# Decode-side attention: PSUM bank assignment for the new-token scores and its waits, the softmax normalisation step, and per-phase semaphore allocation and clearing

A Trainium2 kernel in raw Bass, reviewed for correctness before it was run.

## The reference

~~~python
import jax
import jax.numpy as jnp
from jax import lax
D_MODEL = 1024
BATCH = 1
SEQ = 2048
DEPTH = 2
DEC_BATCH = 8
DEC_SEQ = 4
PAST_LEN = 2048
PAGE_SIZE = 128
FOX_HEAD_DIM = 128
FOX_HEADS = D_MODEL // FOX_HEAD_DIM
FOX_WIDTH = FOX_HEADS * FOX_HEAD_DIM
Q_BLOCK = 128
N_MEM = 256
X_HEADS = 4
X_HEAD_DIM = 128
X_WIDTH = X_HEADS * X_HEAD_DIM
POOL_WINDOWS = (2, 4, 8, 16)
POOL_GROUPS = len(POOL_WINDOWS)
POOL_WIDTH = D_MODEL
POOL_GC = POOL_WIDTH // POOL_GROUPS
POOL_HIST = max(POOL_WINDOWS) - 1
BRANCH_WIDTH = FOX_WIDTH + X_WIDTH
FOX_IN = 3 * FOX_WIDTH + FOX_HEADS + X_WIDTH + BRANCH_WIDTH
POOL_IN = POOL_WIDTH + X_WIDTH + BRANCH_WIDTH
EPS = 1e-6
kernel_name = 'hybrid_fox_pool_memxattn_step'
def rmsnorm(x, g):
    xf = x.astype(jnp.float32)
    r = lax.rsqrt(jnp.mean(xf * xf, axis=-1, keepdims=True) + EPS)
    return (xf * r * g.astype(jnp.float32)).astype(x.dtype)
def mem_kv(mem, g, w):
    kv = rmsnorm(mem, g) @ w
    b = mem.shape[0]
    k = kv[..., :X_WIDTH].reshape(b, N_MEM, X_HEADS, X_HEAD_DIM)
    v = kv[..., X_WIDTH:].reshape(b, N_MEM, X_HEADS, X_HEAD_DIM)
    return k, v
def mem_attend(xq, mk, mv):
    b, t, _ = xq.shape
    q = xq.reshape(b, t, X_HEADS, X_HEAD_DIM)
    s = jnp.einsum('bqhd,bmhd->bhqm', q, mk).astype(jnp.float32) * (X_HEAD_DIM ** -0.5)
    p = jax.nn.softmax(s, axis=-1).astype(mv.dtype)
    return jnp.einsum('bhqm,bmhd->bqhd', p, mv).reshape(b, t, X_WIDTH)
def gated_out(mix, xo, gate, w):
    return (jnp.concatenate([mix, xo], axis=-1) * jax.nn.silu(gate)) @ w
def split_fox(z, b_f):
    lead = z.shape[:-1]
    hs = (FOX_HEADS, FOX_HEAD_DIM)
    q = z[..., :FOX_WIDTH].reshape(lead + hs)
    k = z[..., FOX_WIDTH:2 * FOX_WIDTH].reshape(lead + hs)
    v = z[..., 2 * FOX_WIDTH:3 * FOX_WIDTH].reshape(lead + hs)
    o = 3 * FOX_WIDTH
    f = z[..., o:o + FOX_HEADS]
    o += FOX_HEADS
    xq = z[..., o:o + X_WIDTH]
    gate = z[..., o + X_WIDTH:]
    lf = jax.nn.log_sigmoid((f + b_f).astype(jnp.float32))
    return q, k, v, lf, xq, gate
def split_pool(z):
    return z[..., :POOL_WIDTH], z[..., POOL_WIDTH:POOL_WIDTH + X_WIDTH], z[..., POOL_WIDTH + X_WIDTH:]
def fox_prompt(q, k, v, lf):
    b, t, h, hd = q.shape
    nblk = t // Q_BLOCK
    c = jnp.cumsum(lf, axis=1)
    c_keys = c.transpose(0, 2, 1)
    qb = q.reshape(b, nblk, Q_BLOCK, h, hd).transpose(1, 0, 2, 3, 4)
    cb = c.reshape(b, nblk, Q_BLOCK, h).transpose(1, 0, 3, 2)
    kpos = jnp.arange(t)
    scale = hd ** -0.5
    def one_block(args):
        i, q_i, c_i = args
        s = jnp.einsum('bqhd,bkhd->bhqk', q_i, k).astype(jnp.float32) * scale
        s = s + (c_i[..., :, None] - c_keys[:, :, None, :])
        qpos = i * Q_BLOCK + jnp.arange(Q_BLOCK)
        s = jnp.where(kpos[None, :] <= qpos[:, None], s, -jnp.inf)
        p = jax.nn.softmax(s, axis=-1).astype(v.dtype)
        return jnp.einsum('bhqk,bkhd->bqhd', p, v)
    out = lax.map(one_block, (jnp.arange(nblk), qb, cb))
    return out.transpose(1, 0, 2, 3, 4).reshape(b, t, h * hd)
def fox_sample(q, k_new, v_new, lf_new, k_past, v_past, lf_past):
    db, tn, h, hd = q.shape
    scale = hd ** -0.5
    c_new = jnp.cumsum(lf_new, axis=1).transpose(0, 2, 1)
    suf = jnp.flip(jnp.cumsum(jnp.flip(lf_past, 1), axis=1), 1) - lf_past
    suf = suf.transpose(0, 2, 1)
    s_past = jnp.einsum('bqhd,bkhd->bhqk', q, k_past).astype(jnp.float32) * scale
    s_past = s_past + suf[:, :, None, :] + c_new[:, :, :, None]
    s_new = jnp.einsum('bqhd,bkhd->bhqk', q, k_new).astype(jnp.float32) * scale
    s_new = s_new + (c_new[:, :, :, None] - c_new[:, :, None, :])
    tril = jnp.arange(tn)[None, :] <= jnp.arange(tn)[:, None]
    s_new = jnp.where(tril, s_new, -jnp.inf)
    p = jax.nn.softmax(jnp.concatenate([s_past, s_new], axis=-1), axis=-1).astype(v_new.dtype)
    n_past = k_past.shape[1]
    out = (jnp.einsum('bhqk,bkhd->bqhd', p[..., :n_past], v_past)
           + jnp.einsum('bhqk,bkhd->bqhd', p[..., n_past:], v_new))
    return out.reshape(db, tn, h * hd)
def multiscale_pool(u_ext, pos, w_group, scale):
    b, n, c = u_ext.shape
    t = n - POOL_HIST
    s = jnp.cumsum(u_ext.astype(jnp.float32), axis=1)
    s0 = jnp.concatenate([jnp.zeros((b, 1, c), jnp.float32), s], axis=1)
    end = s0[:, 1 + POOL_HIST:]
    outs = []
    for g, w in enumerate(POOL_WINDOWS):
        sl = slice(g * POOL_GC, (g + 1) * POOL_GC)
        start = s0[:, 1 + POOL_HIST - w:1 + POOL_HIST - w + t, sl]
        cnt = jnp.minimum(w, pos + 1).astype(jnp.float32)[None, :, None]
        outs.append((end[..., sl] - start) / cnt)
    pooled = jnp.concatenate(outs, axis=-1)
    d = (pooled - u_ext[:, POOL_HIST:].astype(jnp.float32)).astype(u_ext.dtype)
    y = jnp.einsum('btgc,gcd->btgd', d.reshape(b, t, POOL_GROUPS, POOL_GC), w_group)
    return y.reshape(b, t, c) * scale
def setup_inputs(seed: int = 0) -> dict:
    key = jax.random.key(seed)
    ks = jax.random.split(key, 20)
    f32 = jnp.float32
    n_pages = PAST_LEN // PAGE_SIZE
    n_used = DEC_BATCH * n_pages
    n_pool = n_used + (n_used + 3) // 4
    def nrm(k, shape, s=1.0):
        return s * jax.random.normal(k, shape, f32)
    page_table = jax.random.permutation(ks[9], n_pool)[:n_used].reshape(DEC_BATCH, n_pages).astype(jnp.int32)
    return {
        'x_prompt': nrm(ks[0], (BATCH, SEQ, D_MODEL)),
        'x_sample': nrm(ks[1], (DEC_BATCH, DEC_SEQ, D_MODEL)),
        'mem_prompt': nrm(ks[2], (BATCH, N_MEM, D_MODEL)),
        'cache_fox_k': nrm(ks[3], (n_pool, PAGE_SIZE, FOX_HEADS, FOX_HEAD_DIM)),
        'cache_fox_v': nrm(ks[4], (n_pool, PAGE_SIZE, FOX_HEADS, FOX_HEAD_DIM)),
        'cache_fox_logf': jax.nn.log_sigmoid(nrm(ks[5], (n_pool, PAGE_SIZE, FOX_HEADS)) + 4.0),
        'cache_mem_k': nrm(ks[6], (DEPTH, DEC_BATCH, N_MEM, X_HEADS, X_HEAD_DIM)),
        'cache_mem_v': nrm(ks[7], (DEPTH, DEC_BATCH, N_MEM, X_HEADS, X_HEAD_DIM)),
        'state_pool': nrm(ks[8], (DEC_BATCH, POOL_HIST, POOL_WIDTH)),
        'page_table': page_table,
        'norm_pre': 1.0 + nrm(ks[10], (DEPTH, D_MODEL), 0.1),
        'norm_post': 1.0 + nrm(ks[11], (DEPTH, D_MODEL), 0.1),
        'mem_norm': 1.0 + nrm(ks[12], (DEPTH, D_MODEL), 0.1),
        'w_mem_kv': nrm(ks[13], (DEPTH, D_MODEL, 2 * X_WIDTH), D_MODEL ** -0.5),
        'fox_w_in': nrm(ks[14], (D_MODEL, FOX_IN), D_MODEL ** -0.5),
        'fox_b_f': nrm(ks[15], (FOX_HEADS,), 0.01),
        'pool_w_in': nrm(ks[16], (D_MODEL, POOL_IN), D_MODEL ** -0.5),
        'pool_w_group': nrm(ks[17], (POOL_GROUPS, POOL_GC, POOL_GC), POOL_GC ** -0.5),
        'pool_scale': 1.0 + nrm(ks[18], (POOL_WIDTH,), 0.1),
        'w_out': nrm(ks[19], (DEPTH, BRANCH_WIDTH, D_MODEL), BRANCH_WIDTH ** -0.5),
    }
def reference(x_prompt, x_sample, mem_prompt, cache_fox_k, cache_fox_v, cache_fox_logf, cache_mem_k, cache_mem_v, state_pool, page_table, norm_pre, norm_post, mem_norm, w_mem_kv, fox_w_in, fox_b_f, pool_w_in, pool_w_group, pool_scale, w_out):
    b, t, _ = x_prompt.shape
    db, tn, _ = x_sample.shape
    n_past = page_table.shape[1] * PAGE_SIZE
    y_p, y_s = x_prompt, x_sample
    mem_k_list, mem_v_list = [], []
    for l in range(DEPTH):
        h_p = rmsnorm(y_p, norm_pre[l])
        h_s = rmsnorm(y_s, norm_pre[l])
        mk_p, mv_p = mem_kv(mem_prompt, mem_norm[l], w_mem_kv[l])
        mem_k_list.append(mk_p)
        mem_v_list.append(mv_p)
        mk_s, mv_s = cache_mem_k[l], cache_mem_v[l]
        if l % 2 == 0:
            q, k, v, lf, xq_p, g_p = split_fox(h_p @ fox_w_in, fox_b_f)
            mix_p = fox_prompt(q, k, v, lf)
            fox_k_p = k.reshape(b * t // PAGE_SIZE, PAGE_SIZE, FOX_HEADS, FOX_HEAD_DIM)
            fox_v_p = v.reshape(b * t // PAGE_SIZE, PAGE_SIZE, FOX_HEADS, FOX_HEAD_DIM)
            fox_lf_p = lf.reshape(b * t // PAGE_SIZE, PAGE_SIZE, FOX_HEADS)
            qs, ks_, vs, lfs, xq_s, g_s = split_fox(h_s @ fox_w_in, fox_b_f)
            k_past = cache_fox_k[page_table].reshape(db, n_past, FOX_HEADS, FOX_HEAD_DIM).astype(ks_.dtype)
            v_past = cache_fox_v[page_table].reshape(db, n_past, FOX_HEADS, FOX_HEAD_DIM).astype(vs.dtype)
            lf_past = cache_fox_logf[page_table].reshape(db, n_past, FOX_HEADS).astype(jnp.float32)
            mix_s = fox_sample(qs, ks_, vs, lfs, k_past, v_past, lf_past)
            fox_k_s, fox_v_s, fox_lf_s = ks_, vs, lfs
        else:
            u_p, xq_p, g_p = split_pool(h_p @ pool_w_in)
            u_ext_p = jnp.concatenate([jnp.zeros((b, POOL_HIST, POOL_WIDTH), u_p.dtype), u_p], axis=1)
            mix_p = multiscale_pool(u_ext_p, jnp.arange(t, dtype=jnp.int32), pool_w_group, pool_scale)
            pool_state_p = u_ext_p[:, -POOL_HIST:]
            u_s, xq_s, g_s = split_pool(h_s @ pool_w_in)
            u_ext_s = jnp.concatenate([state_pool.astype(u_s.dtype), u_s], axis=1)
            mix_s = multiscale_pool(u_ext_s, n_past + jnp.arange(tn, dtype=jnp.int32), pool_w_group, pool_scale)
            pool_state_s = u_ext_s[:, -POOL_HIST:]
        y_p = y_p + rmsnorm(gated_out(mix_p, mem_attend(xq_p, mk_p, mv_p), g_p, w_out[l]), norm_post[l])
        y_s = y_s + rmsnorm(gated_out(mix_s, mem_attend(xq_s, mk_s, mv_s), g_s, w_out[l]), norm_post[l])
    mem_k_p = jnp.stack(mem_k_list)
    mem_v_p = jnp.stack(mem_v_list)
    return (y_p, y_s, fox_k_p, fox_v_p, fox_lf_p, fox_k_s, fox_v_s, fox_lf_s, mem_k_p, mem_v_p, pool_state_p, pool_state_s)
_drawn_inputs = setup_inputs
def setup_inputs(seed=0):
    import zlib
    import numpy as np
    out = dict(_drawn_inputs(seed))
    spreads = {}
    factors = {'fox_b_f': 21.467}
    for name, (base, spread) in spreads.items():
        noise = np.random.default_rng([zlib.crc32(name.encode()), seed]).standard_normal(out[name].shape)
        drawn = base * np.exp(spread * noise) if base else spread * noise
        out[name] = jnp.asarray(drawn.astype(out[name].dtype))
    for name, factor in factors.items():
        out[name] = (out[name] * factor).astype(out[name].dtype)
    return out
~~~

## The kernel before

This version deadlocked:

~~~text
DeadlockException: Deadlock detected!
simulate(): machine quiescent with 7 timeline(s) still parked — deadlock:
  core 0 I-13731: parked on SemWait { wait: SyncWait { sync_type: semaphore, id: 213, ant_name: Some("scores_ready_sf"), wait_mode: sem_ge_reg, wait_value: None, wait_reg: Some("SP_tmp_4397") }, receive_overhead_ns: 0 }
  core 0 I-13877: parked on SemWait { wait: SyncWait { sync_type: semaphore, id: 223, ant_name: Some("v_lo_done_sf"), wait_mode: sem_ge_reg, wait_value: None, wait_reg: Some("Pool_tmp_5413") }, receive_overhead_ns: 8 }
  core 0 I-13895: parked on SemWait { wait: SyncWait { sync_type: semaphore, id: 227, ant_name: Some("mixed_sf"), wait_mode: sem_ge_reg, wait_value: None, wait_reg: Some("PE_PE_bodies_fori_5779_i_snap_5782") }, receive_overhead_ns: 12 }
  core 0 I-7077: parked on SemWait { wait: SyncWait { sync_type: semaphore, id: 224, ant_name: Some("pv_done_sf"), wait_mode: sem_ge_reg, wait_value: None, wait_reg: Some("Activation_tmp_7074") }, receive_overhead_ns: 8 }
  core 0 I-7079: parked on DeviceAcquire { device: Engine { engine: Activation, component: WAIT_STAGE }, role: OTHER, parts: DeviceParts { mask: 65535, mode: 0 } }
  core 0 I-7608: parked on SemWait { wait: SyncWait { sync_type: semaphore, id: 222, ant_name: Some("v_hi_done_sf"), wait_mode: sem_ge_reg, wait_value: None, wait_reg: Some("DVE_tmp_7605") }, receive_overhead_ns: 7 }
[cut]
~~~

Parts that the change does not touch are left out, as marked.

~~~python
from contextlib import ExitStack
import concourse.bass as bass
from concourse import mybir
from concourse.alu_op_type import AluOpType as ALU
F32 = mybir.dt.float32
F32R = mybir.dt.float32r
BF16 = mybir.dt.bfloat16
I32 = mybir.dt.int32
ACT = mybir.ActivationFunctionType
AX = mybir.AxisListType
ds = bass.ds
P = 128
D = 1024
KT = D // P
SEQ = 2048
NQ = SEQ // P
DB, TN = 8, 4
NS = DB * TN
TOK = SEQ + NS
CH = 5
CW = TOK // CH
FH, XH, HD = 8, 4, 128
XW = XH * HD
BW = D + XW
NM = 256
PAGES = 16
EPS = 1e-6
SCALE = float(HD) ** -0.5
NEG = -1e30
LOWEST = -3e38
HIST = 15
class Core:
    def __init__(self, nc, stack, tag):
        self.nc, self.stack, self.tag = nc, stack, tag
    def sb(self, name, shape, dt=F32):
        return self.stack.enter_context(self.nc.sbuf_tensor(f"{name}_{self.tag}", shape, dt))
    def sem(self, name):
        return self.stack.enter_context(self.nc.semaphore(f"{name}_{self.tag}"))
def make_constants(nc, stack, banks):
    g = Core(nc, stack, "const")
    ident = g.sb("ident", [P, P])
    ones = g.sb("ones", [P, P])
    ident_b = g.sb("ident_b", [P, P], BF16)
    mask_b = g.sb("mask_b", [P, P], BF16)
    with ExitStack() as s:
        c = Core(nc, s, "mk")
        made = c.sem("const_made")
        block = s.enter_context(nc.Block())
        @block.gpsimd
        def _(pool):
            nc.gpsimd.memset(ident[:, :], 0.0).then_inc(made, 1)
            nc.gpsimd.memset(ident_b[:, :], 0.0).then_inc(made, 1)
            nc.gpsimd.memset(mask_b[:, :], 0.0).then_inc(made, 1)
            nc.gpsimd.memset(ones[:, :], 1.0).then_inc(made, 1)
            pool.wait_ge(made, 4)
            for t in (ident, ident_b):
# ... lines 57 to 62 left out
def norm_transpose(nc, tag, const, banks, tiles, gain, hT_hi, hT_lo):
# ... lines 64 to 66 left out
    with ExitStack() as s:
# ... lines 68 to 128 left out
        def _(dve):
# ... lines 130 to 132 left out
            def body(pair, t0, tl):
                n, rows = len(tl), tl[-1][1]
                dve.wait_ge(sq_done, t0 + n)
                nc.vector.tensor_scalar(ms[0:rows, 0:n], ss[0:rows, 0:n], 1.0 / D, EPS, ALU.mult,
                                        ALU.add).then_inc(ms_done, 1)
                dve.wait_ge(rt_done, pair + 1)
                nc.vector.reciprocal(ri[0:rows, 0:n], rt[0:rows, 0:n]).then_inc(ri_done, 1)
                dve.wait_ge(ri_done, pair + 1)
                for u, rows, col, src in tl:
                    dve.wait_ge(tr_done, 2 * (t0 + u))
                    nc.vector.scalar_tensor_tensor(xn[0:rows, u, :], x[0:rows, u, :], ri[0:rows, u:u + 1],
                                                   g_bc[0:rows, :], ALU.mult, ALU.mult).then_inc(xn_done, 1)
                for u, rows, col, src in tl:
                    for j in range(2):
# ... lines 147 to 264 left out
def forget_gates(nc, const, banks, fT, logf_cache, page_table, lf_prompt, lf_sample, cT, sufT, cnew, cnew_q):
    ident, ones = const["ident"], const["ones"]
    NPG = DB * PAGES
    with ExitStack() as s:
# ... lines 269 to 330 left out
        def _(act):
# ... lines 332 to 336 left out
            for n in range(4):
                act.wait_ge(ct_d, n + 1)
                nc.scalar.copy(c_row[:, n * 512:(n + 1) * 512], banks[n][0:FH, :]).then_inc(row_d, 1)
            for n in range(4):
                act.wait_ge(suf_d, n + 1)
                nc.scalar.copy(suf_row[:, n * 512:(n + 1) * 512], banks[4 + n % 2][0:DB * FH, :]).then_inc(row_d, 1)
        @block.vector
        def _(dve):
# ... lines 345 to 363 left out
            Z = NQ // 2
# ... lines 365 to 380 left out
        def _(pe):
# ... lines 382 to 389 left out
            Z = NQ // 2
# ... lines 391 to 406 left out
def fox_attention(nc, const, banks, zT, cT, bT, k_out, v_out):
    ident, ones, ident_b, mask_b = (const[n] for n in ("ident", "ones", "ident_b", "mask_b"))
    NCH = NQ // 4
    pieces = [(q + 4) // 4 for q in range(NQ)]
    first = [sum(pieces[:q]) for q in range(NQ + 1)]
    NP = first[NQ]
    TG = 8
    S_BANKS, T_BANKS = banks[0:4], banks[4:6]
    O_BANK, R_BANK = banks[6], banks[7]
    NB = 4
    LAG = 2
    with ExitStack() as s:
# ... lines 419 to 473 left out
        def _(pool):
            with pool.Fori(0, FH) as h:
                for j in range(NCH):
                    pool.wait_ge(rr_d, NCH * h + j + 1)
                    pool.wait_ge(r_done, NCH * h + j)
                    nc.gpsimd.tensor_tensor(dg[:, :, :], ident[:, :].unsqueeze(1).broadcast_to([P, 4, P]),
                                            rr[:, j % 2, :].unsqueeze(2).broadcast_to([P, 4, P]), ALU.mult).then_inc(dg_d, 1)
                    pool.wait_ge(mix_d, NCH * h + j + 2)
                    pool.dma_start(bT[ds(h * P, P), 512 * j:512 * (j + 1)], mix[:, j % 2, :]).then_inc(mix_out[j % 2], 16)
# ... lines 483 to 550 left out
        def _(act):
            with act.Fori(0, FH) as h:
                act.wait_ge(s_done, NP * h)
                act.wait_ge(q_in, 16 * (h + 1))
                nc.scalar.activation(q_hi[:, :], q_raw[:, :], ACT.Copy, scale=SCALE).then_inc(hi_d, 1)
                act.wait_ge(k_in, 16 * (h + 1))
                nc.scalar.activation(k_hi[:, :], k_raw[:, :], ACT.Copy).then_inc(hi_d, 1)
                for g in range(TG):
                    act.wait_ge(kvt, TG * h + g + 1)
                    n = g % 4
                    act.wait_ge(tok_out[n], 16 * (2 * h + g // 4))
                    if g < 4:
                        act.wait_ge(vlo, 4 * h)
                    nc.scalar.copy(tok[:, n, :, :], T_BANKS[g % 2][:, :].rearrange("p (n d) -> p n d", n=4)).then_inc(kve, 1)
                    act.wait_ge(kve, TG * h + g + 1)
                    dst = (k_out if g < 4 else v_out)[4 * n:4 * n + 4, :, ds(h, 1), :]
# ... lines 567 to 653 left out
def memory_kv(nc, tag, const, banks, mem, gain, w, k_out, v_out):
    NT = NM // P
    with ExitStack() as outer:
# ... lines 657 to 659 left out
        with ExitStack() as s:
# ... lines 661 to 680 left out
            def _(dve):
                for k in range(KT):
                    dve.wait_ge(w_in[k % 2], 16 * (k // 2 + 1))
                    nc.vector.tensor_copy(w_hi[:, k, :], raw[:, k % 2, :]).then_inc(hi_d, 1)
                    dve.wait_ge(hi_d, k + 1)
                    nc.vector.tensor_tensor(w_lo[:, k, :], raw[:, k % 2, :], w_hi[:, k, :].bitcast(F32),
                                            ALU.subtract).then_inc(lo_d, 1)
# ... lines 688 to 702 left out
            def _(act):
                for n in range(2 * NT):
                    act.wait_ge(mm, n + 1)
                    nc.scalar.copy(kv[:, n // 2, n % 2, :], banks[n][:, :]).then_inc(ev, 1)
def memory_attention(nc, tag, const, banks, zT, xq_row, gate_row, bT, k_mem, v_mem):
    ident, ones = const["ident"], const["ones"]
    NT = NM // P
    NCH, NPR = NQ // 4, NQ // 2
    S_BANKS, T_BANKS, O_BANKS, R_BANK, K_BANK = banks[0:2], banks[2:4], banks[4:6], banks[6], banks[7]
    with ExitStack() as s:
# ... lines 713 to 746 left out
        def _(pool):
            with pool.Fori(0, XH) as h:
                for j in range(NCH):
                    pool.wait_ge(rr_d, NCH * h + j + 1)
                    pool.wait_ge(r_done, NCH * h + j)
                    nc.gpsimd.tensor_tensor(dg[:, :, :], ident[:, :].unsqueeze(1).broadcast_to([P, 4, P]),
                                            rr[:, j % 2, :].unsqueeze(2).broadcast_to([P, 4, P]), ALU.mult).then_inc(dg_d, 1)
                    pool.wait_ge(mix_d, NCH * h + j + 2)
                    pool.dma_start(bT[ds(D + h * P, P), 512 * j:512 * (j + 1)], mix[:, j % 2, :]).then_inc(mix_out[j % 2], 16)
# ... lines 756 to 817 left out
        def _(act):
            act.sem_inc(p_done, 2)
            for n in range(XH // 2):
                act.wait_ge(kt_d, n + 1)
                nc.scalar.copy(k_hi[:, 2 * n:2 * n + 2, :], K_BANK[:, :].rearrange("p (a m) -> p a m", a=2)).then_inc(khi_d, 1)
            with act.Fori(0, XH) as h:
                for n in range(NPR + 2):
                    if n < NPR:
# ... lines 826 to 830 left out
                        for a in range(2):
# ... lines 832 to 834 left out
                            nc.scalar.activation(pr[:, n % 2, a, :], S_BANKS[n % 2][:, a * NM:(a + 1) * NM], ACT.Exp,
                                                 bias=nm[:, n % 2, a:a + 1],
                                                 accum_out=rs[:, n // 2 % 2, n % 2 * 2 + a:n % 2 * 2 + a + 1]).then_inc(p_done, 1)
                    if 1 <= n <= NPR:
                        m = n - 1
# ... lines 840 to 845 left out
        def _(dve):
# ... lines 847 to 859 left out
            with dve.Fori(0, XH) as h:
# ... lines 861 to 866 left out
                for n in range(NPR + 2):
                    if n < NPR:
                        if n % 2 == 0:
                            j = n // 2
                            dve.wait_ge(qhi_d, NCH * h + j + 1)
                            nc.vector.scalar_tensor_tensor(q_lo[:, j % 2, :], q_raw[:, j % 2, :], SCALE,
                                                           q_hi[:, j % 2, :].bitcast(F32), ALU.mult, ALU.subtract).then_inc(qlo_d, 1)
                        dve.wait_ge(s_done, NPR * h + n + 3)
                        dve.wait_ge(p_done, 2 * (NPR * h + n))
                        nc.vector.tensor_reduce(nm[:, n % 2, :], S_BANKS[n % 2][:, :].rearrange("p (a m) -> p a m", a=2),
                                                axis=AX.X, op=ALU.max, negate=True).then_inc(nm_d, 1)
                    if 1 <= n <= NPR:
# ... lines 879 to 883 left out
                        if m % 2 == 1:
                            dve.wait_ge(p_done, 2 * (NPR * h + m) + 4)
                            nc.vector.reciprocal(rr[:, m // 2 % 2, :], rs[:, m // 2 % 2, :]).then_inc(rr_d, 1)
                    if n >= 3 and n % 2 == 1:
                        j = (n - 3) // 2
                        jj = NCH * h + j
                        dve.wait_ge(r_done, jj + 1)
                        dve.wait_ge(g_in[j % 2], 16 * (NCH // 2 * h + j // 2 + 1))
                        nc.vector.tensor_tensor(gate[:, j % 2, :], gate[:, j % 2, :], R_BANK[:, :], ALU.mult).then_inc(gr_d, 1)
                        dve.wait_ge(gr_d, jj + 1)
                        dve.wait_ge(o_done, jj + 3)
                        dve.wait_ge(mix_out[j % 2], 16 * (NCH // 2 * h + j // 2))
                        nc.vector.tensor_tensor(mix[:, j % 2, :], gate[:, j % 2, :], O_BANKS[j % 2][:, :], ALU.mult).then_inc(mix_d, 1)
def output_projection(nc, tag, banks, bT, w, gain, x_prompt, x_sample, y_prompt, y_sample):
    NK = BW // P
    with ExitStack() as s:
# ... lines 900 to 916 left out
        T = NQ + 1
# ... lines 918 to 975 left out
        def _(dve):
# ... lines 977 to 994 left out
            def body(pair, u, t, rows, col, xs, ys):
# ... lines 996 to 999 left out
                dve.wait_ge(sq_d, 2 * t + 2)
                nc.vector.tensor_tensor(st[0:rows, u, 0:1], ss[0:rows, u, 0:1], ss[0:rows, u, 1:2], ALU.add).then_inc(ms_d, 1)
                dve.wait_ge(ms_d, 2 * t + 1)
                nc.vector.tensor_scalar(st[0:rows, u, 1:2], st[0:rows, u, 0:1], 1.0 / D, EPS, ALU.mult, ALU.add).then_inc(ms_d, 1)
                dve.wait_ge(rt_d, t + 1)
                nc.vector.reciprocal(st[0:rows, u, 3:4], st[0:rows, u, 2:3]).then_inc(ri_d, 1)
                dve.wait_ge(ri_d, t + 1)
                for half in range(2):
                    cols = slice(half * 512, (half + 1) * 512)
                    nc.vector.scalar_tensor_tensor(y[0:rows, u, cols], banks[2 * u + half][0:rows, :], st[0:rows, u, 3:4],
                                                   g_bc[0:rows, cols], ALU.mult, ALU.mult).then_inc(yn_d, 1)
                dve.wait_ge(yn_d, 2 * t + 6)
                dve.wait_ge(x_in[u], 16 * (pair + 1))
                nc.vector.tensor_tensor(y[0:rows, u, :], y[0:rows, u, :], x[0:rows, u, :], ALU.add).then_inc(yx_d, 1)
            def split_next(pair, t):
                split(pair + 1, 0, t + 1, NS_OR_P)
            NS_OR_P = P
# ... lines 1017 to 1020 left out
            NS_OR_P = NS
# ... lines 1022 to 1024 left out
def sample_attention(nc, tag, const, banks, zT, q_row, gate_row, mix_row, bT, heads, pages, k_page, v_page,
# ... lines 1026 to 1028 left out
    R = heads * TN
    LO = 32
    GP = 2
    NG = pages // GP
    NB = 2 if NG > 1 else 1
    TB = heads // 4
    KS = min(4, pages)
    NV = pages + (1 if fox else 0)
    NSC = NG + (1 if fox else 0)
    HW = heads * HD
    W = pages * P
    WP = NV * P
    S_BANKS, T_BANKS, O_BANKS, PT_BANK, X_BANK = banks[0:2], banks[2:4], banks[4:6], banks[6], banks[7]
    with ExitStack() as s:
# ... lines 1043 to 1090 left out
        NPT = 2 if fox else 1
# ... lines 1092 to 1099 left out
        def _(sp):
# ... lines 1101 to 1114 left out
            def body(bk, bv):
                if bk is None:
                    return
                if fox:
                    sp.wait_ge(sc_d, NSC * bk)
                    sp.dma_start(suf[0:R, :], sufT[ds(bk * R, R), :]).then_inc(suf_in, 16)
                for p in range(pages):
# ... lines 1122 to 1124 left out
            bodies(sp, body)
            sp.wait_ge(m_d, DB)
            sp.dma_start(bT[mix_row:mix_row + HW, cols].rearrange("(h p) n -> p h n", p=P), out_all[:, :, :]).then_inc(out_d, 16)
            sp.wait_ge(out_d, 16)
        @block.gpsimd
        def _(pool):
# ... lines 1131 to 1138 left out
            nc.gpsimd.memset(pT[:, :, :].bitcast(F32), 0.0).then_inc(zero_d, 1)
            nc.gpsimd.memset(pb[:, :], 0.0).then_inc(zero_d, 1)
            if fox:
                pool.wait_ge(tabv_in, 16)
# ... lines 1143 to 1160 left out
        def _(pe):
            pe.sem_inc(kt_d, TB * KS)
            pe.sem_inc(s_done, NB)
            pe.sem_inc(pv_d, NV)
            pe.wait_ge(zero_d, 4 if fox else 3)
            pe.wait_ge(eye_d, 1)
            if fox:
                pe.wait_ge(kn_d, 2)
            def body(bk, bv):
                for gt, gs, gv in order():
# ... lines 1171 to 1175 left out
                                pe.wait_ge(ktl_d, TB * pages * bk + i + 1)
                                for h in range(4):
                                    last = nc.tensor.transpose(T_BANKS[i % 2][:, h * P:(h + 1) * P],
                                                               k_raw[:, p % KS, (4 * n + h) * P:(4 * n + h + 1) * P], ident[:, :])
                                last.then_inc(kt_d, 1)
                    if bk is not None and gs is not None:
                        if gs == 0:
                            pe.wait_ge(qx_d, 2 * bk + 2)
                        pe.wait_ge(ktl_d, TB * (pages * bk + (gs + 1) * GP) + 2)
                        pe.wait_ge(hi_d, NSC * bk + gs + 1)
                        pe.wait_ge(low_d, NSC * bk + gs - NB + 1 if gs >= NB else NSC * bk)
                        out = S_BANKS[gs % NB][:, 0:GP * P]
                        for h in range(heads):
                            q = qx[:, h * P:(h + 1) * P]
                            nc.tensor.matmul(out, q, kT_hi[:, gs % NB, h, :], start=(h == 0), stop=False)
                            last = nc.tensor.matmul(out, q, kT_lo[:, gs % NB, h, :], start=False, stop=(h == heads - 1))
                        last.then_inc(s_done, 1)
                        if fox and gs == NG - 1:
                            pe.wait_ge(m_d, bk)
                            out = X_BANK[:, 0:TN]
                            for h in range(heads):
                                q = qx[:, h * P:(h + 1) * P]
                                nc.tensor.matmul(out, q, kn_hi[:, h, ds(TN * bk, TN)], start=(h == 0), stop=False)
                                last = nc.tensor.matmul(out, q, kn_lo[:, h, ds(TN * bk, TN)], start=False, stop=(h == heads - 1))
                            last.then_inc(s_done, 1)
                    if bv is not None and gv is not None:
                        if gv == 0:
                            pe.wait_ge(pn_d, bv + 1)
                            for p in range(NV):
                                if p == 0:
                                    pe.wait_ge(ptl_d, NPT * bv)
                                if p == 16:
                                    pe.wait_ge(low_d, NSC * (bv + 1))
                                    pe.wait_ge(hi_d, NSC * (bv + 1) + NB)
                                bank = PT_BANK[:, p * LO:(p + 1) * LO] if p < 16 else X_BANK[:, 0:LO]
                                if p in (0, 16):
                                    pe.sem_inc(p_seen, 1)
                                last = nc.tensor.transpose(bank[:, 0:R], pb[0:R, p * P:(p + 1) * P], ident[0:R, 0:R])
                                if p in (min(NV, 16) - 1, 16):
                                    last.then_inc(pt_d, 1)
                            pe.wait_ge(ptl_d, NPT * bv + NPT)
                            pe.wait_ge(o_d, TB * bv)
                        for p in v_pages(gv):
                            pe.wait_ge(vl_d, NV + NV * bv + p + 1)
                            for n in range(TB):
                                out = O_BANKS[n][:, :]
                                vs = slice(n * 512, (n + 1) * 512)
                                nc.tensor.matmul(out, pT[:, p, :], v_hi[:, p % 2, vs], start=(p == 0), stop=False)
                                last = nc.tensor.matmul(out, pT[:, p, :], v_lo[:, p % 2, vs], start=False, stop=(p == NV - 1))
                            last.then_inc(pv_d, 1)
                    if bv is not None and gv == NG - 1:
                        pe.wait_ge(o_d, TB * bv + TB)
                        if fox and bk is not None:
                            pe.wait_ge(hi_d, NSC * (bk + 1) + NB)
                            pe.wait_ge(low_d, NSC * (bk + 1))
                        for h in range(heads):
                            last = nc.tensor.matmul(X_BANK[:, h * LO:(h + 1) * LO], o_sb[:, h * P:(h + 1) * P], eye2[:, :],
                                                    start=True, stop=True)
                        last.then_inc(x_d, 1)
            bodies(pe, body)
        @block.scalar
        def _(act):
            act.wait_ge(set_in, 32)
            nc.scalar.activation(qs_hi[:, :, :], q_raw[:, :, :], ACT.Copy, scale=SCALE).then_inc(set_d, 1)
            act.wait_ge(zero_d, 4 if fox else 3)
            def body(bk, bv):
                for gt, gs, gv in order():
                    if bk is not None and gt is not None:
                        for p in range(gt * GP, (gt + 1) * GP):
                            for n in range(TB):
                                i = TB * p + n
                                act.wait_ge(kt_d, TB * KS + TB * pages * bk + i + 1)
                                act.wait_ge(s_done, NSC * bk + gt + 1 if gt < NB else NSC * bk + gt + 1)
                                nc.scalar.copy(kT_hi[:, gt % NB, 4 * n:4 * n + 4, (p % GP) * P:(p % GP + 1) * P],
                                               T_BANKS[i % 2][:, :].rearrange("p (h n) -> p h n", h=4)).then_inc(kth_d, 1)
                    if bv is not None and gv is not None:
                        if gv == 0:
                            act.wait_ge(pt_d, NPT * bv + 1)
                            act.wait_ge(pv_d, NV * bv + NV)
                            n = min(NV, 16)
                            nc.scalar.copy(pT[:, 0:n, 0:R], PT_BANK[:, 0:n * LO].rearrange("p (n r) -> p n r", r=LO)[:, :, 0:R]).then_inc(pth_d, 1)
                            if fox:
                                act.wait_ge(pt_d, NPT * bv + 2)
                                nc.scalar.copy(pT[:, 16, 0:R], X_BANK[:, 0:R]).then_inc(pth_d, 1)
                        for p in v_pages(gv):
                            if p < pages:
                                act.wait_ge(v_in[p], 16 * (bv + 1))
                            else:
                                act.wait_ge(vn_in, 16 * (bv + 1))
                            prev = p - 2 if p >= 2 else (NV - 1 if NV % 2 == 1 and p == 0 else NV - 2 if NV % 2 == 1 or p == 0 else NV - 1) - NV
                            act.wait_ge(pv_d, NV + NV * bv + prev + 1)
                            nc.scalar.copy(v_hi[:, p % 2, :], v_raw[:, p, :]).then_inc(vh_d, 1)
                    if bk is not None and gs is not None:
                        act.wait_ge(s_done, NB + NSC * bk + gs + 1)
                        act.wait_ge(sc_d, NSC * bk + gs)
                        nc.scalar.copy(low[0:R, :], S_BANKS[gs % NB][LO:LO + R, 0:GP * P]).then_inc(low_d, 1)
                        if fox and gs == NG - 1:
                            act.wait_ge(s_done, NB + NSC * bk + NSC)
                            nc.scalar.copy(low_n[0:R, :], X_BANK[LO:LO + R, 0:TN]).then_inc(low_d, 1)
                    if bv is not None and gv == NG - 1:
                        for n in range(TB):
                            act.wait_ge(pv_d, NV + NV * bv + NV)
                            act.wait_ge(x_d, bv)
                            nc.scalar.copy(o_sb[:, n * 512:(n + 1) * 512], O_BANKS[n][0:2 * LO, :]).then_inc(o_d, 1)
                    if bk is not None and gs == NG - 1:
                        act.wait_ge(nm_d, bk + 1)
                        act.wait_ge(pt_d, NPT * bk)
                        w = W + (TN if fox else 0)
                        nc.scalar.activation(pb[0:R, 0:w], sc[0:R, 0:w], ACT.Exp, bias=nm[0:R, :],
                                             accum_out=rs[0:R, :]).then_inc(p_d, 1)
            bodies(act, body)
        @block.vector
        def _(dve):
            dve.sem_inc(ktl_d, 2)
            dve.sem_inc(hi_d, NB)
            dve.sem_inc(vl_d, NV)
            nc.vector.tensor_add(eye2[:, :], ident[0:2 * LO, 0:LO], ident[0:2 * LO, LO:2 * LO]).then_inc(eye_d, 1)
            dve.wait_ge(set_d, 1)
            dve.wait_ge(zero_d, 4 if fox else 3)
            nc.vector.scalar_tensor_tensor(qs_lo[:, :, :], q_raw[:, :, :], SCALE, qs_hi[:, :, :].bitcast(F32), ALU.mult,
                                           ALU.subtract).then_inc(set_d, 1)
            if fox:
                dve.wait_ge(kn_in, 16 * (1 + 3 * heads))
                nc.vector.tensor_copy(kn_hi[:, :, :], kn_raw[:, :, :]).then_inc(kn_d, 1)
                dve.wait_ge(kn_d, 1)
                nc.vector.tensor_tensor(kn_lo[:, :, :], kn_raw[:, :, :], kn_hi[:, :, :].bitcast(F32), ALU.subtract).then_inc(kn_d, 1)
                nc.vector.tensor_tensor(c_bias[:, :, :], c_qry[:, :].unsqueeze(2).broadcast_to([R, DB, TN]),
                                        c_key[:, :, :], ALU.subtract).then_inc(bias_d, 1)
                dve.wait_ge(bias_d, 1)
                nc.vector.tensor_tensor(c_bias[:, :, :], c_bias[:, :, :], mask[:, :].unsqueeze(1).broadcast_to([R, DB, TN]),
                                        ALU.add).then_inc(bias_d, 1)
                dve.wait_ge(bias_d, 2)
            dve.wait_ge(set_d, 2)
            dve.wait_ge(set_in, 32)
            def diag(t, off):
                return t[:, off:off + heads * (P + TN)].rearrange("p (h x) -> p h x", x=P + TN)[:, :, 0:TN]
            def body(bk, bv):
                if bk is not None:
                    dve.wait_ge(s_done, NB + NSC * bk)
                    nc.vector.tensor_copy(diag(qx, 0), qs_hi[:, :, ds(TN * bk, TN)].bitcast(F32)).then_inc(qx_d, 1)
                    nc.vector.tensor_copy(diag(qx, LO), qs_lo[:, :, ds(TN * bk, TN)].bitcast(F32)).then_inc(qx_d, 1)
                for gt, gs, gv in order():
                    if bv is not None and gt == 0 or bk is None and gs == 0:
                        if bk is None or gt == 0:
                            dve.wait_ge(p_d, bv + 1)
                            nc.vector.reciprocal(rr[0:R, :], rs[0:R, :]).then_inc(rr_d, 1)
                            dve.wait_ge(rr_d, bv + 1)
                            w = W + (TN if fox else 0)
                            nc.vector.tensor_scalar(pb[0:R, 0:w], pb[0:R, 0:w], rr[0:R, :], None, ALU.mult).then_inc(pn_d, 1)
                    if bk is not None and gt is not None:
                        for p in range(gt * GP, (gt + 1) * GP):
                            for n in range(TB):
                                i = TB * p + n
                                at = (slice(None), gt % NB, slice(4 * n, 4 * n + 4), slice((p % GP) * P, (p % GP + 1) * P))
                                dve.wait_ge(kth_d, TB * pages * bk + i + 1)
                                nc.vector.tensor_tensor(kT_lo[at], T_BANKS[i % 2][:, :].rearrange("p (h n) -> p h n", h=4),
                                                        kT_hi[at].bitcast(F32), ALU.subtract).then_inc(ktl_d, 1)
                    if bv is not None and gv is not None:
                        if gv == 0:
                            n = min(NV, 16)
                            dve.wait_ge(pth_d, NPT * bv + 1)
                            nc.vector.tensor_tensor(pT[:, 0:n, LO:LO + R],
                                                    PT_BANK[:, 0:n * LO].rearrange("p (n r) -> p n r", r=LO)[:, :, 0:R],
                                                    pT[:, 0:n, 0:R].bitcast(F32), ALU.subtract).then_inc(ptl_d, 1)
                            if fox:
                                dve.wait_ge(pth_d, NPT * bv + 2)
                                nc.vector.tensor_tensor(pT[:, 16, LO:LO + R], X_BANK[:, 0:R], pT[:, 16, 0:R].bitcast(F32),
                                                        ALU.subtract).then_inc(ptl_d, 1)
                        for p in v_pages(gv):
                            dve.wait_ge(vh_d, NV * bv + p + 1)
                            nc.vector.tensor_tensor(v_lo[:, p % 2, :], v_raw[:, p, :], v_hi[:, p % 2, :].bitcast(F32),
                                                    ALU.subtract).then_inc(vl_d, 1)
                    if bk is not None and gs is not None:
# ... lines 1349 to 1351 left out
                        if gs == 0:
                            dve.wait_ge(p_d, bk)
                        if fox:
                            dve.wait_ge(suf_in, 16 * (bk + 1))
                            dve.wait_ge(s_done, NB + NSC * bk + gs + 1)
                            nc.vector.scalar_tensor_tensor(dst, suf[0:R, k0:k0 + GP * P], c_qry[:, ds(bk, 1)], src,
                                                           ALU.add, ALU.add).then_inc(hi_d, 1)
                            dve.wait_ge(hi_d, NB + NSC * bk + gs + 1)
                            dve.wait_ge(low_d, NSC * bk + gs + 1)
                            nc.vector.tensor_tensor(dst, dst, low[0:R, :], ALU.add).then_inc(sc_d, 1)
                        else:
                            dve.wait_ge(low_d, NSC * bk + gs + 1)
                            nc.vector.tensor_tensor(dst, src, low[0:R, :], ALU.add).then_inc(hi_d, 1)
                            dve.wait_ge(hi_d, NB + NSC * bk + gs + 1)
                            dve.sem_inc(sc_d, 1)
                        if fox and gs == NG - 1:
                            dst = sc[0:R, W:W + TN]
                            dve.wait_ge(s_done, NB + NSC * bk + NSC)
                            nc.vector.tensor_tensor(dst, c_bias[:, ds(bk, 1), :].rearrange("r o t -> r (o t)"),
                                                    X_BANK[0:R, 0:TN], ALU.add).then_inc(hi_d, 1)
                            dve.wait_ge(hi_d, NB + NSC * bk + NSC)
                            dve.wait_ge(low_d, NSC * bk + NSC)
                            nc.vector.tensor_tensor(dst, dst, low_n[0:R, :], ALU.add).then_inc(sc_d, 1)
                        if gs == NG - 1:
                            dve.wait_ge(sc_d, NSC * bk + NSC)
                            nc.vector.tensor_reduce(nm[0:R, :], sc[0:R, :], axis=AX.X, op=ALU.max, negate=True).then_inc(nm_d, 1)
                    if bv is not None and gv == NG - 1:
                        dve.wait_ge(x_d, bv + 1)
                        at = (slice(None), slice(None), ds(TN * bv, TN))
                        own = X_BANK[:, 0:heads * (LO + TN)].rearrange("p (h x) -> p h x", x=LO + TN)[:, :, 0:TN]
                        nc.vector.tensor_tensor(out_all[at], own, g_all[at], ALU.mult).then_inc(m_d, 1)
            bodies(dve, body)
def pool_mixing(nc, const, banks, zT, state, w_group, scale, bT, state_prompt, state_sample):
    ident = const["ident"]
    G, CT = 4, 2
    Z = 16
    EXT = HIST + TN
    TAIL = TOK - (SEQ - HIST)
    with ExitStack() as s:
# ... lines 1391 to 1437 left out
        def _(pool):
# ... lines 1439 to 1445 left out
            for g in range(G):
                pool.wait_ge(u_in[g % 2], 16 * (g // 2 + 1))
                src = u[:, g % 2, 1, :]
                for n in range(levels[g]):
# ... lines 1450 to 1453 left out
                    dst = acc[n % 2][:, 1, :]
                    nc.gpsimd.tensor_tensor(dst[:, Z:], src[:, Z:], src[:, Z - 2 ** n:Z + SEQ - 2 ** n], ALU.add).then_inc(sum_p, 1)
                    src = dst
        @block.vector
        def _(dve):
# ... lines 1459 to 1473 left out
            for g in range(G):
# ... lines 1475 to 1477 left out
                for n in range(levels[g]):
# ... lines 1479 to 1482 left out
                    dst = acc[n % 2][:, 0, :]
                    nc.vector.tensor_tensor(dst[:, Z:], src[:, Z:], src[:, Z - sh:Z + SEQ - sh], ALU.add).then_inc(sum_v, 1)
                    src = dst
                    lo = 2 * sh - 1
                    for ct in range(CT):
                        nc.vector.tensor_tensor(exa[n % 2][:, ct, :, lo:], exs[:, ct, :, lo:], exs[:, ct, :, lo - sh:EXT - sh], ALU.add).then_inc(ex_d, 1)
                    n_ex += CT
                    exs = exa[n % 2][:, :, :, :]
# ... lines 1491 to 1504 left out
                head = last[:, :, Z:Z + w]
                nc.vector.tensor_tensor(dd[:, :, 0:w], head, inv[:, 0:w].unsqueeze(1).broadcast_to([P, CT, w]), ALU.mult).then_inc(d_d, 1)
                dve.wait_ge(d_d, 4 * g + 3)
                nc.vector.tensor_tensor(dd[:, :, 0:w], dd[:, :, 0:w], u[:, g % 2, :, Z:Z + w], ALU.subtract).then_inc(d_d, 1)
# ... lines 1509 to 1511 left out
                for i in range(CT * CH):
# ... lines 1513 to 1517 left out
                    nc.vector.scalar_tensor_tensor(mix[at], banks[ch][:, 0:CW], sc_col[:, CT * g + ct:CT * g + ct + 1],
                                                   gate[at], ALU.mult, ALU.mult).then_inc(mx_d, 1)
        @block.tensor
        def _(pe):
# ... lines 1522 to 1550 left out
        def _(act):
            for n in range(2):
                act.wait_ge(tt_d, n + 1)
                nc.scalar.copy(tail_t[:, n * 512:(n + 1) * 512], banks[5 if n == 0 else 0][0:TAIL, :]).then_inc(tc_d, 1)
            for g in range(G):
                act.wait_ge(d_d, 4 * g + 4)
                if g:
                    act.wait_ge(y_d, CT * CH * g)
                nc.scalar.copy(d_hi[:, :, :], dd[:, :, :]).then_inc(dh_d, 1)
                act.wait_ge(mx_d, CT * CH * (g + 1))
                r0 = g * CT * P
# ... lines 1562 to 1564 left out
def decoder_step(nc, ins, outs):
# ... lines 1566 to 1572 left out
    def scratch(name, shape):
        return nc.dram_tensor(name, shape, F32, kind="Internal").ap()
# ... lines 1575 to 1580 left out
    with ExitStack() as s:
        banks = [s.enter_context(nc.psum_tensor(f"bank{i}", [P, 512], F32)) for i in range(8)]
# ... lines 1583 to 1590 left out
        with ExitStack() as s0:
            fT = s0.enter_context(nc.sbuf_tensor("fT", [FH, TOK], F32))
            with ExitStack() as s1:
                hi, lo = (s1.enter_context(nc.sbuf_tensor(f"h0{n}", [P, KT, TOK], F32R)) for n in ("hi", "lo"))
# ... lines 1595 to 1611 left out
        with ExitStack() as s1:
            hi, lo = (s1.enter_context(nc.sbuf_tensor(f"h1{n}", [P, KT, TOK], F32R)) for n in ("hi", "lo"))
# ... lines 1614 to 1620 left out
def sample_kv_out(nc, const, banks, zT, k_out, v_out):
    with ExitStack() as s:
# ... lines 1623 to 1642 left out
        def _(act):
            for n in range(4):
                act.wait_ge(tr, n + 1)
                nc.scalar.copy(tok[:, n // 2, n % 2 * 512:(n % 2 + 1) * 512], banks[n][0:NS, :]).then_inc(cp, 1)
_INS = ["x_prompt", "x_sample", "mem_prompt", "cache_fox_k", "cache_fox_v", "cache_fox_logf", "cache_mem_k", "cache_mem_v",
        "state_pool", "page_table", "norm_pre", "norm_post", "mem_norm", "w_mem_kv", "fox_w_in", "fox_b_f", "pool_w_in",
        "pool_w_group", "pool_scale", "w_out"]
_OUTS = [(1, SEQ, D), (DB, TN, D), (NQ, P, FH, HD), (NQ, P, FH, HD), (NQ, P, FH), (DB, TN, FH, HD), (DB, TN, FH, HD),
         (DB, TN, FH), (2, 1, NM, XH, HD), (2, 1, NM, XH, HD), (1, HIST, D), (DB, HIST, D)]
def kernel(**inputs):
# ... lines 1653 to 1657 left out
    for name in _INS:
        a = _np.ascontiguousarray(inputs[name])
        arrays[f"in_{name}"] = a
        ins.append(nc.dram_tensor(f"in_{name}", a.shape, mybir.dt.from_np(a.dtype), kind="ExternalInput").ap())
    outs = [nc.dram_tensor(f"out_{i}", shape, F32, kind="ExternalOutput").ap() for i, shape in enumerate(_OUTS)]
# ... lines 1663 to 1666 left out
~~~

## The change

The change removes the cycle in which TensorE waited for the previous item's mixed output before scoring the new tokens, although it produces that output only later in the same step. New-token scores move from `X_BANK` to `PT_BANK`, which is free once the previous item's probabilities have been transposed and split, and the waits follow the banks. The normalisation now runs once per item, at `gt == 0`, in the drain pass as well. Each `Core` collects its semaphores, takes them from the far end of the free list, and clears them together when its stack unwinds.

~~~diff
--- before.py
+++ after.py
@@ -31,12 +31,19 @@
 HIST = 15
 class Core:
     def __init__(self, nc, stack, tag):
         self.nc, self.stack, self.tag = nc, stack, tag
+        self.sems = []
+        stack.callback(self.clear)
+    def clear(self):
+        if self.sems:
+            self.nc.clear_and_free_semaphores(self.sems)
     def sb(self, name, shape, dt=F32):
         return self.stack.enter_context(self.nc.sbuf_tensor(f"{name}_{self.tag}", shape, dt))
     def sem(self, name):
-        return self.stack.enter_context(self.nc.semaphore(f"{name}_{self.tag}"))
+        free = self.nc.free_semaphores
+        self.sems.append(self.nc.alloc_semaphore(f"{name}_{self.tag}", num=free[-1]))
+        return self.sems[-1]
 def make_constants(nc, stack, banks):
     g = Core(nc, stack, "const")
     ident = g.sb("ident", [P, P])
     ones = g.sb("ones", [P, P])
@@ -1190,10 +1197,10 @@
                             nc.tensor.matmul(out, q, kT_hi[:, gs % NB, h, :], start=(h == 0), stop=False)
                             last = nc.tensor.matmul(out, q, kT_lo[:, gs % NB, h, :], start=False, stop=(h == heads - 1))
                         last.then_inc(s_done, 1)
                         if fox and gs == NG - 1:
-                            pe.wait_ge(m_d, bk)
-                            out = X_BANK[:, 0:TN]
+                            pe.wait_ge(ptl_d, NPT * bk)
+                            out = PT_BANK[:, 0:TN]
                             for h in range(heads):
                                 q = qx[:, h * P:(h + 1) * P]
                                 nc.tensor.matmul(out, q, kn_hi[:, h, ds(TN * bk, TN)], start=(h == 0), stop=False)
                                 last = nc.tensor.matmul(out, q, kn_lo[:, h, ds(TN * bk, TN)], start=False, stop=(h == heads - 1))
@@ -1202,12 +1209,12 @@
                         if gv == 0:
                             pe.wait_ge(pn_d, bv + 1)
                             for p in range(NV):
                                 if p == 0:
-                                    pe.wait_ge(ptl_d, NPT * bv)
-                                if p == 16:
                                     pe.wait_ge(low_d, NSC * (bv + 1))
                                     pe.wait_ge(hi_d, NSC * (bv + 1) + NB)
+                                if p == 16:
+                                    pe.wait_ge(m_d, bv)
                                 bank = PT_BANK[:, p * LO:(p + 1) * LO] if p < 16 else X_BANK[:, 0:LO]
                                 if p in (0, 16):
                                     pe.sem_inc(p_seen, 1)
                                 last = nc.tensor.transpose(bank[:, 0:R], pb[0:R, p * P:(p + 1) * P], ident[0:R, 0:R])
@@ -1224,11 +1231,10 @@
                                 last = nc.tensor.matmul(out, pT[:, p, :], v_lo[:, p % 2, vs], start=False, stop=(p == NV - 1))
                             last.then_inc(pv_d, 1)
                     if bv is not None and gv == NG - 1:
                         pe.wait_ge(o_d, TB * bv + TB)
-                        if fox and bk is not None:
-                            pe.wait_ge(hi_d, NSC * (bk + 1) + NB)
-                            pe.wait_ge(low_d, NSC * (bk + 1))
+                        if not fox:
+                            pe.wait_ge(m_d, bv)
                         for h in range(heads):
                             last = nc.tensor.matmul(X_BANK[:, h * LO:(h + 1) * LO], o_sb[:, h * P:(h + 1) * P], eye2[:, :],
                                                     start=True, stop=True)
                         last.then_inc(x_d, 1)
@@ -1270,9 +1276,9 @@
                         act.wait_ge(sc_d, NSC * bk + gs)
                         nc.scalar.copy(low[0:R, :], S_BANKS[gs % NB][LO:LO + R, 0:GP * P]).then_inc(low_d, 1)
                         if fox and gs == NG - 1:
                             act.wait_ge(s_done, NB + NSC * bk + NSC)
-                            nc.scalar.copy(low_n[0:R, :], X_BANK[LO:LO + R, 0:TN]).then_inc(low_d, 1)
+                            nc.scalar.copy(low_n[0:R, :], PT_BANK[LO:LO + R, 0:TN]).then_inc(low_d, 1)
                     if bv is not None and gv == NG - 1:
                         for n in range(TB):
                             act.wait_ge(pv_d, NV + NV * bv + NV)
                             act.wait_ge(x_d, bv)
@@ -1314,15 +1320,14 @@
                     dve.wait_ge(s_done, NB + NSC * bk)
                     nc.vector.tensor_copy(diag(qx, 0), qs_hi[:, :, ds(TN * bk, TN)].bitcast(F32)).then_inc(qx_d, 1)
                     nc.vector.tensor_copy(diag(qx, LO), qs_lo[:, :, ds(TN * bk, TN)].bitcast(F32)).then_inc(qx_d, 1)
                 for gt, gs, gv in order():
-                    if bv is not None and gt == 0 or bk is None and gs == 0:
-                        if bk is None or gt == 0:
-                            dve.wait_ge(p_d, bv + 1)
-                            nc.vector.reciprocal(rr[0:R, :], rs[0:R, :]).then_inc(rr_d, 1)
-                            dve.wait_ge(rr_d, bv + 1)
-                            w = W + (TN if fox else 0)
-                            nc.vector.tensor_scalar(pb[0:R, 0:w], pb[0:R, 0:w], rr[0:R, :], None, ALU.mult).then_inc(pn_d, 1)
+                    if bv is not None and gt == 0:
+                        dve.wait_ge(p_d, bv + 1)
+                        nc.vector.reciprocal(rr[0:R, :], rs[0:R, :]).then_inc(rr_d, 1)
+                        dve.wait_ge(rr_d, bv + 1)
+                        w = W + (TN if fox else 0)
+                        nc.vector.tensor_scalar(pb[0:R, 0:w], pb[0:R, 0:w], rr[0:R, :], None, ALU.mult).then_inc(pn_d, 1)
                     if bk is not None and gt is not None:
                         for p in range(gt * GP, (gt + 1) * GP):
                             for n in range(TB):
                                 i = TB * p + n
@@ -1367,9 +1372,9 @@
                         if fox and gs == NG - 1:
                             dst = sc[0:R, W:W + TN]
                             dve.wait_ge(s_done, NB + NSC * bk + NSC)
                             nc.vector.tensor_tensor(dst, c_bias[:, ds(bk, 1), :].rearrange("r o t -> r (o t)"),
-                                                    X_BANK[0:R, 0:TN], ALU.add).then_inc(hi_d, 1)
+                                                    PT_BANK[0:R, 0:TN], ALU.add).then_inc(hi_d, 1)
                             dve.wait_ge(hi_d, NB + NSC * bk + NSC)
                             dve.wait_ge(low_d, NSC * bk + NSC)
                             nc.vector.tensor_tensor(dst, dst, low_n[0:R, :], ALU.add).then_inc(sc_d, 1)
                         if gs == NG - 1:
~~~

## The check

The check is the build for the chip, then a run in the instruction-level simulator with its race detector on. The run must end, and the outputs must be finite and agree with the reference within bounds. The ways it can end:

A. it passes
B. a data race: two accesses to the same memory (SBUF, PSUM or DRAM) that nothing orders, a PSUM bank conflict among them
C. a semaphore race: a wait that different increments can meet, or an increment or clear that is not ordered with a wait and can change what the wait sees
D. deadlock or hang: instructions wait on each other for ever, whether the build finds the cycle, the simulator stops, or the run times out
E. NaN or inf turns up in an output or on the way
F. wrong values: finite, but they differ from the reference by more than the check allows
G. a read of memory that was never written or still holds another tile's data, or an access out of bounds
H. the build refuses the kernel: no space, an operand or instruction that the hardware rules do not allow, or a check of the builder such as low-precision accumulation
I. the chip stops the program with an error

## The review, before the run

For the fox call the constants are heads=8, R=32, NG=8, NB=2, TB=2, NV=17, NSC=9, NPT=2. `order()` and `bodies()` are not shown. From the waits, `gs` trails `gt` by one step, and `bv = bk - 1` inside the loop.

**The old cycle.** TensorE stood at `pe.wait_ge(m_d, bk)`. That count needs `x_d` of item bk-1, which TensorE issues at `gv == NG - 1`, after the scores in its own order. The replacement is `pe.wait_ge(ptl_d, NPT * bk)`. VectorE brings `ptl_d` to 2(bk-1)+2 = 2bk at `gv == 0` of the same trip, seven groups earlier. For bk=0 the wait is for 0.

ScalarE and VectorE handle `gv` before `gs`, while TensorE does `gs` first. At the last step ScalarE needs `pv_d` of page 14 before it can fill page 16. TensorE supplies it after the scores, which wait for `hi_d`/`low_d` of group 5 and for `ktl_d` and `ptl_d` counts that VectorE reaches in earlier steps. ScalarE then copies `low_n` and `o_sb`, TensorE issues `x_d`, and VectorE issues `m_d`. No cycle remains there.

**PT_BANK.**
- The writers are the 16 transposes and the new-token matmuls.
- Transposes then scores: `ptl_d` covers VectorE's read directly, and ScalarE's read through `pth_d`.
- Scores then the next transposes: at p==0 the waits are `low_d >= 9(bv+1)` and `hi_d >= 9(bv+1)+2`. ScalarE makes 8+1 `low_d` increments per item. VectorE makes 9 `hi_d` increments per item on top of the initial 2. Both counts are exact and include the `low_n` copy and the `c_bias` add.
- The removed `ptl_d, NPT * bv` wait is redundant, because TensorE already waited for that count after the previous item's transposes.
- ScalarE reads partitions 32–63 and VectorE 0–31. These are different quadrants, the same arrangement as `S_BANKS`.

**X_BANK.**
- Transpose 16 waits `m_d >= bv`, so item bv-1's `own` read is over.
- The output matmuls follow `ptl_d >= 2bv+2`, which covers both readers of page 16.
- Without fox there is no page 16, and the added `if not fox` wait on `m_d` guards the bank.

**Normalisation.** The old condition was true at both `gt == 0` and `gs == 0` in the drain pass, so the last item would be scaled twice. Now there is one `pn_d` per item, after `p_d >= bv+1` and `rr_d >= bv+1`. The next Exp into `pb` waits `pt_d >= NPT*bk`.

**Safe by count.**
- `kT_hi` slots: `s_done >= NSC*bk+gt+1`.
- `v_hi` slots with NV=17: prev is -1 for p=0 and -2 for p=1, matching the slots' last users, pages 16 and 15.
- `o_sb`: `x_d >= bv`.
- `sc` and `nm`: `p_d >= bk`.
- `low_n`: `sc_d`.
- `out_all`: `m_d >= 8`, one increment per item.

**Shapes and accumulation.** `PT_BANK[:, 0:TN]` takes a single accumulation group of 16 matmuls over all 128 partitions. Rows 0–63 are therefore written before they are read, and nothing else opens a group in that bank meanwhile. The diagonal read of `X_BANK` ends at column 256, inside what was written.

**Semaphores, the least trusted place.** `stack.callback(self.clear)` is registered when the `Core` is made, before the Block is entered, so the clear is emitted after the Block closes. If closing a Block joins the engines, the clear follows every wait of its own phase.

Nothing visible orders the clear before the next phase's first increments, such as `pe.sem_inc(kt_d, TB * KS)`. Safety rests on `free[-1]` handing out numbers not just freed. The fox phase takes roughly 55, with 16 for `v_in` alone. The old report shows ids 213–227 well into its list.

If freed numbers return to the other end and two neighbouring phases fit in the pool, a whole phase and its join separate a clear from reuse. If freed numbers go to the end, or the pool wraps, a clear could meet a new increment. The explicit choice of the far end suggests rotation, and Pool's own order plus the `zero_d` waits cover part of a wrapped case. The shown code cannot settle this.

Phases after the old stop, such as the second layer's pool mixing, are an ordinary remaining risk.

Chances: A 0.47, B 0.08, C 0.19, D 0.09, E 0.02, F 0.07, G 0.03, H 0.04, I 0.01.

Forecast: A.

## The result

The version passed the check.

## Why

The earlier run decides the main point. Its report parks TensorE on `mixed_sf`, at a value held in a loop register.

- In the before code as printed, TensorE's only wait on `m_d` is `pe.wait_ge(m_d, bk)`, ahead of the new-token scores.
- The holder comes later in TensorE's own body. `last.then_inc(x_d, 1)` under `gv == NG - 1` leads to VectorE's `m_d` increment.
- TensorE therefore waited for a count that needed its own later instruction. The report also shows ScalarE on `pv_done_sf` and VectorE on `v_hi_done_sf`, the value-product chain that TensorE feeds.

**The new wait.** `pe.wait_ge(ptl_d, NPT * bk)` asks for 2·bk in the fox call. With `bv = bk - 1`, TensorE has already waited for `NPT * bv + NPT` = 2·bk at `gv == 0`, before it could use the probabilities. The wait adds no new dependence.

**PT_BANK.** The wait covers both readers of the transposes, because VectorE's `ptl_d` follows ScalarE's `pth_d`.

In the other direction, the waits at `p == 0` require `low_d` of 9(bv+1) and `hi_d` of 9(bv+1)+2. A second chain gives the same order:
- the score additions wait on `hi_d` and `low_d`;
- `nm_d` follows `sc_d`;
- the Exp follows `nm_d`;
- `pn_d` follows `p_d`.

In the memory call the same waits ask for bv+1 and bv+2. One increment per item and the initial one supply them.

All three uses of the new-token scores moved together. A reader left on `X_BANK` would have taken values other than the new-token scores (not run).

**X_BANK.** `pe.wait_ge(m_d, bv)` at page 16 asks only for the earlier items. With `bv + 1` it would wait for a product that TensorE enables later in the same body, and the cycle would return (not run). The output matmuls follow `ptl_d` of `NPT * bv + NPT`, so page 16 has been read by then.

**Normalisation.** When `bk` is None, the old condition holds at `gt == 0` and again at `gs == 0`. If `order()` reaches them in separate steps, the last item's `pb` is multiplied by `rr` twice. The earlier run stopped before any output could show this (not run). The new condition scales once per item.

**Semaphores.** `stack.callback(self.clear)` is registered when the `Core` is made. In `make_constants` this precedes `s.enter_context(nc.Block())`, so unwinding closes the Block first and then clears. A `Core` made after its Block would clear before the Block closes (not run).

The pass shows that the numbers chosen by `free[-1]` and the clears met no fault in this run. It does not show how the free list orders returned numbers, nor whether the old `nc.semaphore` form would have failed once the deadlock was gone. No run takes the bank change and the semaphore change separately.

## On a chip

The pass does not show real engine timing: ScalarE and VectorE may read the new-token scores from `PT_BANK` at once, on partitions 32–63 and 0–31. The Trainium skill, "PSUM — Partial Sum Buffer", reports different quadrants of one bank as clean when measured, so this place looks safe. How semaphore clearing and number reuse behave on a chip rests on nothing shown.

## The review in hindsight

The review was right. The deciding step was placing TensorE's `m_d` wait ahead of its own `x_d` in code order. It then checked that `ptl_d` reaches 2·bk at `gv == 0`, and counted in the `low_n` copy and the `c_bias` add, the two readers of the moved scores. The parked `mixed_sf` wait in the earlier report supports the first half.

It has three small gaps. The counts for the waits at `p == 0` were worked out only for the fox call, although the change makes the memory call execute them too. Those counts also hold: one `low_d` and one `hi_d` increment per item, plus the initial `hi_d`.

It presented those waits as what protects `PT_BANK`. It did not note that `pn_d` already carries the same order through `p_d`, `nm_d` and `sc_d`. Seeing this could have lowered the chance for a data race.

The statement that the fox phase takes "roughly 55" semaphores is an estimate: the uses in the printed code come to about 50, 16 of them for `v_in`, and the allocation lines are left out. Calling the semaphore change the least trusted place was fair, and the review said that the shown code could not settle it.

## What to carry to other kernels

When a wait deadlocks, write out the waiting engine's own program order and see whether the count needs an instruction it issues later; the earlier run failed in just that way. When a result moves to another PSUM bank, move every reader with it and recount the waits on both banks, for every set of parameters that uses the code. A wait that an earlier wait on the same engine already implies, with nothing lowering the semaphore in between, cannot add a cycle, so look for that first when judging a replacement.
